# A change to a kernel

A Trainium2 kernel in Tile for eight cores. Each change is traced through the code before it is run; then its result is given, and at the end why.

## The inputs

From the reference program:

~~~python
D_MODEL = 1024
BATCH = 1
SEQ = 1024
DEPTH = 1
GRID_W = 64
CTX_LEN = 256
RET_HEADS = 8
RET_DK = 64
RET_DV = 64
RET_W = RET_HEADS * RET_DK
RET_VW = RET_HEADS * RET_DV
RET_CHUNK = 128
NA_HEADS = 8
NA_DH = 64
NA_W = NA_HEADS * NA_DH
NA_WIN_H = 8
NA_WIN_W = 16
D_FF = 4 * D_MODEL
ROPE_BASE = 10000.0
EPS = 1e-6
NEG_INF = -1e30
IN_COLS = 2 * RET_W + 2 * RET_VW + 3 * NA_W + 2 * D_MODEL
SPLIT_AT = (RET_W, 2 * RET_W, 2 * RET_W + RET_VW, 2 * RET_W + 2 * RET_VW,
            2 * RET_W + 2 * RET_VW + NA_W, 2 * RET_W + 2 * RET_VW + 2 * NA_W,
            2 * RET_W + 2 * RET_VW + 3 * NA_W)
kernel_name = 'hybrid_retention_natten_dit_block'
_drawn_inputs = setup_float32
def setup_float32(seed: int = 0) -> dict:
    key = jax.random.key(0)
    ks = jax.random.split(key, 18)
    def nrm(k, shape, s):
        return jax.random.normal(k, shape, jnp.float32) * s
    base_logit = jnp.asarray(np.log(2.0 ** (5 + np.arange(RET_HEADS)) - 1.0), jnp.float32)
    return {
        'x': nrm(ks[0], (BATCH, SEQ, D_MODEL), 1.0),
        'c': nrm(ks[1], (BATCH, D_MODEL), 1.0),
        'ctx': nrm(ks[2], (BATCH, CTX_LEN, D_MODEL), 1.0),
        'c_ctx': nrm(ks[3], (D_MODEL,), 1.0),
        'w_ada': nrm(ks[4], (DEPTH, D_MODEL, 6 * D_MODEL), 0.5 * D_MODEL ** -0.5),
        'b_ada': nrm(ks[5], (DEPTH, 6 * D_MODEL), 0.02),
        'norm_pre_mix': 1.0 + nrm(ks[6], (DEPTH, D_MODEL), 0.02),
        'norm_post_mix': 1.0 + nrm(ks[7], (DEPTH, D_MODEL), 0.02),
        'norm_pre_ffn': 1.0 + nrm(ks[8], (DEPTH, D_MODEL), 0.02),
        'norm_post_ffn': 1.0 + nrm(ks[9], (DEPTH, D_MODEL), 0.02),
        'w_in': nrm(ks[10], (DEPTH, D_MODEL, IN_COLS), D_MODEL ** -0.5),
        'ret_decay_logit': base_logit[None, None, :] + nrm(ks[11], (DEPTH, 2, RET_HEADS), 0.05),
        'w_ret_out': nrm(ks[12], (DEPTH, RET_VW, D_MODEL), RET_VW ** -0.5),
        'na_rpb': nrm(ks[13], (DEPTH, NA_HEADS, 2 * NA_WIN_H - 1, 2 * NA_WIN_W - 1), 0.02),
        'w_na_out': nrm(ks[14], (DEPTH, NA_W, D_MODEL), NA_W ** -0.5),
        'w_o': nrm(ks[15], (DEPTH, D_MODEL, D_MODEL), D_MODEL ** -0.5),
        'w_ff1': nrm(ks[16], (DEPTH, D_MODEL, D_FF), D_MODEL ** -0.5),
        'w_ff2': nrm(ks[17], (DEPTH, D_FF, D_MODEL), D_FF ** -0.5),
    }
def setup_float32(seed=0):
    import zlib
    import numpy as np
    out = dict(_drawn_inputs(seed))
    spreads = {}
    factors = {'norm_pre_mix': 4.958,
     'norm_post_mix': 22.74,
     'norm_pre_ffn': 30.889,
     'norm_post_ffn': 32.518,
     'na_rpb': 30.199}
    for name, (base, spread) in spreads.items():
        noise = np.random.default_rng([zlib.crc32(name.encode()), seed]).standard_normal(out[name].shape)
        drawn = base * np.exp(spread * noise) if base else spread * noise
        out[name] = __import__('jax').numpy.asarray(drawn.astype(out[name].dtype))
    for name, factor in factors.items():
        out[name] = (out[name] * factor).astype(out[name].dtype)
    return out
def setup_inputs():
    return {k: jnp.asarray(v).astype(jnp.bfloat16) for k, v in setup_float32(0).items()}
~~~

## The kernel

This version passes the check below. Parts that the changes do not touch are left out, as marked.

~~~python
import numpy as np
import ml_dtypes
import concourse.bass as bass
from concourse import mybir
BF = mybir.dt.bfloat16
F32 = mybir.dt.float32
ACTF = mybir.ActivationFunctionType
ALU = mybir.AluOpType
AX = mybir.AxisListType
GROUPS = [list(range(8))]
# ... lines 11 to 16 stand in the diff
    "w1_0": 0,
    "w1_1": 8192,
    "fin": 16384,
    "w1_2": 16384,
    "w1_3": 24576,
    "wf": 24576,
    "wc": 31744,
    "w1_4": 32768,
    "wgf": 36864,
# ... lines 26 to 33 left out
    "osq": 51200,
    "qq": 51200,
    "on": 53248,
    "R": 54272,
    "Rb": 56320,
    "ckw": 57344,
# ... lines 40 to 47 left out
    "qst": 65536,
    "x1": 67584,
    "kst": 67584,
    "x2": 69632,
    "tk": 16384,
# ... lines 53 to 55 left out
    "qk": 74752,
    "x5": 75776,
    "kw": 77824,
# ... lines 59 to 61 left out
    "qfb": 81920,
# ... lines 63 to 67 left out
    "gs": 86016,
# ... lines 69 to 71 left out
    "xT": 98304,
    "w2_11": 106496,
    "w2_12": 114688,
    "w7": 114688,
    "wg": 122880,
    "w2_13": 122880,
    "xcT": 126976,
# ... lines 79 to 99 left out
def _tables():
    idx = np.arange(P)
    tok = np.arange(1024)
    inv = 10000.0 ** (-np.arange(0, 32, 2, dtype=np.float32) / 32.0)
    row = (tok // 64).astype(np.float32)
    col = (tok % 64).astype(np.float32)
    ang = np.concatenate([row[:, None] * inv, col[:, None] * inv], axis=-1)
# ... lines 107 to 114 stand in the diff
    jr = np.stack([127 - idx, idx], 1).astype(np.float32)
    cr = np.stack([255 - idx, idx, 127 - idx, idx + 128], 1).astype(np.float32)
    c = idx % 64
    kc = np.arange(64)
    c0 = np.clip(c - 8, 0, 48)
# ... lines 120 to 130 stand in the diff
    x = ins["x"][0]
    w_in = ins["w_in"][0].rearrange("(k p) f -> p k f", p=P)
    w_in4 = w_in[:, :, 0:3584].rearrange("p k (s h) -> p k s h", h=512)
    w_ada = ins["w_ada"][0].rearrange("(k p) f -> p k f", p=P)
    out = outs[0][0]
    pid = nc.sync.partition_id()
# ... lines 137 to 140 left out
    with (
# ... lines 142 to 144 left out
        tc.sbuf_pool(name="work", bufs=2) as wk,
        tc.psum_pool(name="psum", bufs=2) as pp,
    ):
        def T(name, shape, dt):
            return mp.tile(shape, dt, name=name, offset=OFF[name])
        def big():
            return pp.tile([P, 1024], F32, name="big", tag="big")
        def mm():
            return pp.tile([P, 512], F32, name="mm", tag="mm")
        def tp():
            return pp.tile([P, 8, P], BF, name="tp", tag="tp")
        def flat(ap):
            return ap.rearrange("p a b -> p (a b)")
        cb = p.tile([P, cb_np.shape[1]], BF, name="cb")
        cf = p.tile([P, cf_np.shape[1]], F32, name="cf")
        identt = p.tile([P, P], BF, name="ident")
# ... lines 161 to 167 stand in the diff
        m2 = p.tile([P, 8, 4], F32, name="m2")
        G = p.tile([P, 8, 256], BF, name="G")
        yT = p.tile([P, 8, P], BF, name="yT")
        cc_cm = tc.collective(replica_groups=GROUPS, shared_outs=[ag1[:], m2[:], G[:], yT[:]], sems=4)
        cc = cc_cm.__enter__()
        def send(i, dst, src, **kw):
            return cc.remote_dma_broadcast_einops(dst, src, remote_sem=cc.sems[i], **kw)
        def recv(i, inc, dst):
            return cc.wait_inc(cc.sems[i], inc, acquire=[dst])
# ... lines 177 to 184 left out
        lg = p.tile([P, 2], BF, name="lg")
        nc.scalar.dma_start(out=lg[:], in_=ins["ret_decay_logit"].rearrange("a b c -> a (b c)").partition_broadcast(P).rearrange("p a b -> p (a b)"))
        rp = T("rp", [16, P], BF)
        ones = p.tile([P, P], BF, name="ones")
        nc.gpsimd.memset(ones[:], 1.0)
        nc.gpsimd.memset(rp[:], 0.0)
        neghalf = p.tile([P, 8], F32, name="neghalf")
        nc.gpsimd.memset(neghalf[:], -0.5)
        nc.scalar.dma_start(out=rp[1:16, 48:79], in_=ins["na_rpb"][0, 0])
        xt = []
        def loadx(i):
            t = T(f"x{i}" if i < 8 else f"c{i - 8}", [P, 1024], BF)
            nc.sync.dma_start(out=t[:], in_=x[i * P:(i + 1) * P, :] if i < 8 else ins["ctx"][0][(i - 8) * P:(i - 7) * P, :])
            xt.append(t)
        w7 = T("w7", [P, 8, 7, 64], BF)
        def loadw(slot, s):
            return nc.sync.dma_start(out=w7[:, :, slot, :], in_=w_in4[:, :, s, bass.ds(pid * 64, 64)])
# ... lines 202 to 205 left out
        nc.scalar.activation(out=warm[:], in_=ones[:, 0:1], func=ACTF.Tanh)
        pv = tp()
        nc.tensor.transpose(pv[:, 0, 0:40], v1[:], ident[0:40, 0:40])
        vc = p.tile([P, 40], F32, name="vc")
        nc.vector.tensor_copy(vc[:], pv[:, 0, 0:40])
        th = p.tile([P, 16], F32, name="th")
        nc.scalar.activation(out=th[:], in_=vc[:, 0:16], func=ACTF.Tanh, scale=0.5)
        nc.vector.tensor_scalar(out=th[:], in0=th[:], scalar1=0.5, scalar2=0.5, op0=ALU.mult, op1=ALU.add)
        sil = p.tile([P, 16], F32, name="sil")
        nc.vector.tensor_tensor(out=sil[:], in0=th[:], in1=vc[:, 0:16], op=ALU.mult)
        sl = p.tile([P, 4, 8], BF, name="sl")
# ... lines 217 to 222 stand in the diff
                nc.tensor.matmul(pa[:, 4 * j:4 * j + 4], lhsT=wada1[:, k, j * P:(j + 1) * P], rhs=sl[:, :, k], start=(k == 0), stop=(k == 7))
        pas = p.tile([P, 8], F32, name="pas")
        nc.vector.tensor_copy(pas[:], pa[:, 0:8])
        pav = pas[:].rearrange("p (j l) -> p j l", l=4)
        am = p.tile([P, 2, 2], F32, name="am")
# ... lines 228 to 233 stand in the diff
            loadx(i)
        loadw(0, 4)
        loadw(1, 5)
# ... lines 237 to 242 stand in the diff
        nc.sync.dma_start(out=wg[:], in_=w_in[:, :, bass.ds(pid * 256 + 3584, 256)])
        v2 = T("v2", [28, P], BF)
        nc.sync.dma_start(out=v2[24:28, :], in_=ins["b_ada"][0][bass.ds(pid * 512 + 2048, 512)].rearrange("(k p) -> k p", p=P))
        for j, nm in enumerate(("norm_post_mix", "norm_pre_ffn", "norm_post_ffn")):
            nc.sync.dma_start(out=v2[8 * j:8 * j + 8, :], in_=ins[nm][0].rearrange("(k p) -> k p", p=P))
        wada2 = T("wada2", [P, 8, 512], BF)
# ... lines 249 to 259 left out
        def paced(dma):
            if len(pace) > 1:
                after(dma, pace[-2])
            pace.append(dma)
# ... lines 264 to 283 left out
        xT = T("xT", [P, 8, 1024], BF)
        xcT = T("xcT", [P, 8, 256], BF)
        tk = T("tk", [P, 8, 5, 64], BF)
        wf = T("wf", [P, 8, 7, 64], BF)
        wc = T("wc", [P, 8, 5, 64], BF)
        wgf = T("wgf", [P, 8, 256], BF)
        bb = p.tile([P, 320], BF, name="bb")
        def xprep(i):
            pt = tp()
            for b in range(8):
                nc.tensor.transpose(pt[:, b, :], xt[i][:, b * P:(b + 1) * P], ident)
            nc.vector.tensor_copy(xT[:, :, i * P:(i + 1) * P] if i < 8 else xcT[:, :, (i - 8) * P:(i - 7) * P], pt[:])
            sq = wk.tile([P, 1024], BF, name="sq", tag="sq")
            nc.scalar.activation(out=sq[:], in_=xt[i][:], func=ACTF.Square, scale=1.0 / 32, accum_out=ssx[:, i:i + 1])
            nc.gpsimd.tensor_scalar(out=rsx[:, i:i + 1], in0=ssx[:, i:i + 1], scalar1=1e-6, scalar2=None, op0=ALU.add)
            nc.gpsimd.tensor_tensor(out=rsx[:, i:i + 1], in0=rsx[:, i:i + 1], in1=neghalf[:, 0:1], op=ALU.pow)
        def tokproj(t):
            ps = mm()
# ... lines 302 to 307 stand in the diff
        nc.vector.tensor_tensor(out=m1[:].rearrange("p l g -> p g l"), in0=ag1[:].rearrange("p r (j l) -> p (r j) l", l=2),
                                in1=vc[:, 24:40].unsqueeze(2).to_broadcast([P, 16, 2]), op=ALU.add)
        nc.vector.scalar_tensor_tensor(out=amul[:], in0=m1[:, :, 8:16], scalar=1.0, in1=vc[:, 16:24].unsqueeze(1).to_broadcast([P, 2, 8]), op0=ALU.add, op1=ALU.mult)
        nc.vector.tensor_copy(shb[:], m1[:, :, 0:8])
        for k in range(8):
            nc.vector.tensor_scalar(out=wf[:, k, 2:7, :], in0=w7[:, k, 2:7, :], scalar1=amul[:, 0, k:k + 1], scalar2=None, op0=ALU.mult)
        pb = mm()
        for k in range(8):
            nc.tensor.matmul(pb[:, 0:320], lhsT=shb[:, 0, k:k + 1].to_broadcast([P, P]), rhs=flat(w7[:, k, 2:7, :]), start=(k == 0), stop=(k == 7))
        xprep(0)
# ... lines 318 to 345 stand in the diff
        bt = p.tile([P, 2], F32, name="bt")
        nc.vector.tensor_copy(bt[:], pbt[:, 0:2])
        bq = p.tile([64, 1], F32, name="bq")
        nc.vector.tensor_scalar(out=bq[:], in0=bt[0:64, 0:1], scalar1=-0.125, scalar2=None, op0=ALU.mult)
        pbc = mm()
        for k in range(8):
            nc.tensor.matmul(pbc[:, 0:192], lhsT=shb[:, 1, k:k + 1].to_broadcast([P, P]), rhs=flat(w7[:, k, 2:5, :]), start=(k == 0), stop=(k == 7))
        bbc = p.tile([P, 192], BF, name="bbc")
        nc.scalar.copy(out=bbc[:], in_=pbc[:, 0:192])
        rhl = p.tile([P, 2, 10], BF, name="rhl")
        nc.vector.tensor_copy(rhl[:, 0, :], rsx[:])
        nc.vector.tensor_tensor(out=rhl[:, 1, :], in0=rsx[:], in1=rhl[:, 0, :], op=ALU.subtract)
        prs = tp()
# ... lines 359 to 438 stand in the diff
        bbg = p.tile([P, 256], BF, name="bbg")
        nc.scalar.copy(out=bbg[:], in_=pbg[:, 0:256])
        nb = T("nb", [P, 15, 64], BF)
        nc.vector.scalar_tensor_tensor(out=nb[:], in0=rt[:], scalar=-1.0, in1=cm.unsqueeze(1).to_broadcast([P, 15, 64]), op0=ALU.mult, op1=ALU.add)
        nbias = {}
        def edge_table(t, e0):
            te = T(f"nbe{t}", [P, 12, 64], BF)
            nc.gpsimd.tensor_copy(te[:, 0:8, :], nb[:, e0:e0 + 8, :])
            nc.gpsimd.memset(te[:, 8:12, :], 0.0)
            nbias[t] = te
        edge_table(0, 7)
        edge_table(1, 5)
# ... lines 451 to 458 left out
        pv2 = tp()
        nc.tensor.transpose(pv2[:, 0, 0:28], v2[:], ident[0:28, 0:28])
        gv = p.tile([P, 28], F32, name="gv")
        nc.vector.tensor_copy(gv[:], pv2[:, 0, 0:28])
        pa2 = mm()
# ... lines 464 to 468 left out
        nc.vector.tensor_tensor(out=am2[:], in0=pa2v[:, :, 0], in1=gv[:, 24:28], op=ALU.add)
        nc.vector.tensor_tensor(out=am2[:], in0=am2[:], in1=pa2v[:, :, 1], op=ALU.add)
        nM = send(1, m2[:], am2[:], repeat="R p c -> S p R c")
        loadw2(1, 2)
        loadw2(1, 3)
        ycat = T("ycat", [P, 8, P], BF)
        gs = T("gs", [P, 8, 256], BF)
        def gates(t):
            ps = mm()
            for k in range(8):
                nc.tensor.matmul(ps[:, 0:256], lhsT=xT[:, k, t * P:(t + 1) * P], rhs=wgf[:, k, :], start=(k == 0), stop=(k == 7))
            gp = wk.tile([P, 256], BF, name="gp", tag="gp")
            nc.vector.scalar_tensor_tensor(out=gp[:], in0=ps[:, 0:256], scalar=rsx[:, t:t + 1], in1=bbg[:], op0=ALU.mult, op1=ALU.add)
            nc.scalar.activation(out=gs[:, t, :], in_=gp[:], func=ACTF.Tanh, scale=0.5)
        nap = {}
        def na_scores(t):
            edge = t in (0, 1, 6, 7)
            k0 = P * (0 if t < 2 else (4 if t >= 6 else t - 2))
            nl = 512 if edge else 640
            w = nl + 256
            q_ = qst[:, t * P:(t + 1) * P]
            S = big()
            nc.tensor.matmul(S[:, 0:512], lhsT=q_, rhs=kst[:, k0:k0 + 512], start=True, stop=True)
            if not edge:
                nc.tensor.matmul(S[:, 512:640], lhsT=q_, rhs=kst[:, k0 + 512:k0 + 640], start=True, stop=True)
            nc.tensor.matmul(S[:, nl:w], lhsT=q_, rhs=kcst[:], start=True, stop=True)
            sb = wk.tile([P, 896], F32, name="sb", tag="sb")
            mn = wk.tile([P, 1], F32, name="mn", tag="mn")
            nc.vector.tensor_tensor_reduce(out=sb[:, 0:w], in0=S[:, 0:w], in1=flat(nbias[t][:])[:, 0:w],
                                           scale=1.0, scalar=3e38, op0=ALU.add, op1=ALU.min, accum_out=mn[:])
            pr = wk.tile([P, 896], BF, name="pr", tag="pr")
            sm = wk.tile([P, 1], F32, name="sm", tag="sm")
            nc.scalar.activation(out=pr[:, 0:w], in_=sb[:, 0:w], func=ACTF.Exp, scale=-1.0, bias=mn[:, 0:1], accum_out=sm[:])
            nap[t] = (pr, sm, w // P, k0 // P)
        def na_transpose(t):
            pr, sm, nblk, base = nap[t]
            pt = tp()
            for j in range(nblk):
                nc.tensor.transpose(pt[:, j, :], pr[:, j * P:(j + 1) * P], ident)
            prT = wk.tile([P, 7, P], BF, name="prT", tag="prT")
            if t % 2 == 0:
                nc.vector.tensor_copy(prT[:, 0:nblk, :], pt[:, 0:nblk, :])
            else:
                nc.scalar.copy(out=prT[:, 0:nblk, :], in_=pt[:, 0:nblk, :])
            nap[t] += (prT,)
        def na_values(t):
            pr, sm, nblk, base, prT = nap[t]
            rc = wk.tile([P, 1], F32, name="rc", tag="rc")
            nc.vector.reciprocal(out=rc[:], in_=sm[:])
            on_ = mm()
            for j in range(nblk):
# ... lines 520 to 545 stand in the diff
        R = T("R", [P, 8, 64], F32)
        nc.vector.tensor_copy(R[0:64, 0, :], pst[0:64, 0:64])
        nc.vector.tensor_copy(R[64:128, 7, :], pst[64:128, 0:64])
# ... lines 549 to 569 stand in the diff
            nc.tensor.matmul(po[:, c * 64:(c + 1) * 64], lhsT=qfb[:, c, :], rhs=Rb[:, c, :], start=False, stop=True)
        osq = T("osq", [P, 8, 64], F32)
        nc.scalar.activation(out=osq[:], in_=po[:].rearrange("p (c e) -> p c e", e=64), func=ACTF.Square, scale=0.25)
        on = T("on", [P, 8, 64], BF)
# ... lines 574 to 629 stand in the diff
        yps = big()
# ... lines 631 to 637 stand in the diff
                nc.tensor.matmul(pN2[:, 0:256], lhsT=yT[64:128, h, :], rhs=wm[64:128, h, s], start=(h == 0), stop=(h == 7))
            ma = wk.tile([P, 256], BF, name="ma", tag="pr")
            nc.vector.scalar_tensor_tensor(out=ma[:], in0=Gf[:, s], scalar=1.0, in1=pR[:, 0:256], op0=ALU.add, op1=ALU.mult)
# ... lines 641 to 651 stand in the diff
                    nc.tensor.matmul(yps[:, s], lhsT=mT[:, k, :], rhs=wo[:, k, s], start=(k == 0), stop=(k == 7))
        def tp2():
# ... lines 654 to 665 stand in the diff
            nc.gpsimd.tensor_scalar(out=v[:], in0=ss[:, 0:1], scalar1=ss[:, 1:2], scalar2=1e-6, op0=ALU.add, op1=ALU.add)
            nc.gpsimd.tensor_tensor(out=o[:], in0=v[:], in1=neghalf[:, 0:1], op=ALU.pow)
        def square(src, s, acc):
            sq2 = wk.tile([P, 512], BF, name="sq2", tag="sw")
            nc.scalar.activation(out=sq2[:, 0:s.stop - s.start], in_=src[:, s], func=ACTF.Square, scale=1.0 / 32, accum_out=acc)
        H = [slice(0, 512), slice(512, 1024)]
# ... lines 672 to 676 left out
        for n in range(2):
            square(yps, H[n], ssy[:, n:n + 1])
            nc.vector.tensor_tensor(out=zt[:, H[n]], in0=yps[:, H[n]], in1=GT[0][:, H[n]], op=ALU.mult)
        rstd(rsy, ssy, "y")
        for n in range(2):
            nc.vector.scalar_tensor_tensor(out=x1[:, H[n]], in0=zt[:, H[n]], scalar=rsy[:, 0:1], in1=xown[:, H[n]], op0=ALU.mult, op1=ALU.add)
# ... lines 683 to 685 left out
        nc.vector.tensor_scalar(out=dz[:], in0=ident, scalar1=rsz[:, 0:1], scalar2=None, op0=ALU.mult)
        h2T = T("h2T", [P, 8, P], BF)
        pz = big()
        for b in range(8):
            nc.tensor.matmul(pz[:, b * P:(b + 1) * P], lhsT=x1[:, b * P:(b + 1) * P], rhs=dz[:], start=True, stop=True)
        for b in range(8):
            s = slice(b * P, (b + 1) * P)
            if b % 2 == 0:
                nc.vector.tensor_scalar(out=h2T[:, b, :], in0=pz[:, s], scalar1=amul2[:, b:b + 1], scalar2=m2f[:, 8 + b:9 + b], op0=ALU.mult, op1=ALU.add)
            else:
                nc.scalar.activation(out=h2T[:, b, :], in_=pz[:, s], func=ACTF.Identity, scale=amul2[:, b:b + 1], bias=m2f[:, 8 + b:9 + b])
        hid = []
        for q in range(8):
            ps = mm()
            for j in range(4):
                for k in range(8):
                    nc.tensor.matmul(ps[:, j * P:(j + 1) * P], lhsT=w1[q][:, k, j * P:(j + 1) * P], rhs=h2T[:, k, :], start=(k == 0), stop=(k == 7))
            r = wk.tile([P, 512], BF, name="r", tag="pr")
            nc.scalar.activation(out=r[:], in_=ps[:], func=ACTF.Relu)
            h_ = T(f"hid{q}", [P, 4, P], BF)
            nc.vector.tensor_tensor(out=flat(h_[:]), in0=r[:], in1=r[:], op=ALU.mult)
            hid.append(h_)
# ... lines 708 to 710 left out
        for i, s in enumerate((slice(0, 512), slice(512, 768), slice(768, 1024))):
            y2 = mm()
# ... lines 713 to 717 left out
            square(y2, slice(0, w), ss2[:, i:i + 1])
            nc.vector.tensor_tensor(out=zt[:, s], in0=y2[:, 0:w], in1=GT[1][:, s], op=ALU.mult)
            if i == 1:
                nc.gpsimd.tensor_tensor(out=ss2[:, 0:1], in0=ss2[:, 0:1], in1=ss2[:, 1:2], op=ALU.add)
        rstd(rs2, ss2[:, 0:3:2], "f")
        every = T("every", [P, 8, 1024], BF)
        with tc.collective(replica_groups=GROUPS, shared_outs=[every[:]], sems=1) as cc:
            for n in range(2):
                nc.vector.scalar_tensor_tensor(out=fin[:, H[n]], in0=zt[:, H[n]], scalar=rs2[:, 0:1], in1=x1[:, H[n]], op0=ALU.mult, op1=ALU.add)
            n_ = cc.remote_dma_broadcast_einops(every[:], fin[:], remote_sem=cc.sems[0], repeat="R p c -> S p R c")
# ... lines 728 to 730 left out
~~~

## The check

Each version is built for the chip and then run in the instruction-level simulator with its race detector on. The run must end, and the outputs must be finite and agree with the reference within bounds. A version can fail by a data race, a semaphore race, a deadlock, NaN or inf, wrong values, a read of memory that it has not written, or a refusal by the build. The simulator fills memory that was never written with NaN and refuses most reads of bytes that still belong to an earlier tile. Tile gives a tile its slot at its first write; tiles of one tag take their slots in the order in which the code first writes them, while other ready work may be reordered; a deadlock over slots is found when the kernel is built. The race detector takes semaphore waits and drains, with what follows from them, as order. Queue order serves between TensorE's matmuls and transposes, except in the row-tile case below; on another engine it does not order a compute instruction's write after an earlier compute instruction's read, whatever the distance. It also counts as data races, when nothing orders them, two engines on one PSUM bank and 32-partition quadrant, reads included; two matmuls from different row tiles of one tiling mode into one bank and quadrant; and two Pool instructions in which different Q7 cores both read or both write the same 16 partitions, the cores being counted from each operand's start partition. A wait on an engine's compute instruction covers its earlier compute instructions. Most reads of SBUF or PSUM bytes last written under another tensor's name are refused, padding included.

## Change 1, to the kernel above

~~~diff
--- before.py
+++ after.py
@@ -11,6 +11,7 @@
 P = 128
 BIG = 1e30
 OFF = {
+    "rbs": 51200,
     "ycat": 57856,
     "D": 49152,
     "every": 0,
@@ -107,8 +108,8 @@
     cos, sin = np.cos(ang), np.sin(ang)
     cosd = np.concatenate([cos, cos], -1).reshape(8, P, 64).transpose(1, 0, 2).reshape(P, 512)
     sind = np.concatenate([-sin, sin], -1).reshape(8, P, 64).transpose(1, 0, 2).reshape(P, 512)
-    mask = ((idx[:, None] % 10 == np.arange(10)[None, :]) & (idx[:, None] < 20)).astype(np.float32)
-    cb = np.concatenate([cosd, sind, mask], 1).astype(ml_dtypes.bfloat16)
+    cb = np.concatenate([cosd, sind], 1).astype(ml_dtypes.bfloat16)
+    sel = np.repeat((np.arange(20)[:, None] % 10 == np.arange(10)[None, :]), P, 1).astype(ml_dtypes.bfloat16)
     A = np.maximum(idx[None, :] - idx[:, None], 0).astype(np.float32)
     B = np.maximum(idx[:, None] - idx[None, :], 0).astype(np.float32)
     E = np.where(idx[:, None] < 64, idx[None, :] + 1, P - idx[None, :]).astype(np.float32)
@@ -120,11 +121,12 @@
     ok = (kc[None, :] >= c0[:, None]) & (kc[None, :] < c0[:, None] + 16)
     cm = np.where(ok, 0.0, BIG).astype(np.float32)
     cf = np.concatenate([A, B, E, jr, cr, cm], 1).astype(np.float32)
-    return np.eye(P).astype(ml_dtypes.bfloat16), cb, cf
+    return np.eye(P).astype(ml_dtypes.bfloat16), cb, cf, sel
 def kernel(tc, ins, outs):
     nc = tc.nc
-    id_np, cb_np, cf_np = _tables()
+    id_np, cb_np, cf_np, sel_np = _tables()
     id_d = nc.inline_tensor(id_np)
+    sel_d = nc.inline_tensor(sel_np)
     cb_d = nc.inline_tensor(cb_np)
     cf_d = nc.inline_tensor(cf_np)
     pad_d = nc.dram_tensor("rpb_pad", [16, 64, 128], BF)
@@ -161,7 +163,6 @@
         ident = identt[:]
         cosd = cb[:, 0:512].rearrange("p (t h) -> p t h", h=64)
         sind = cb[:, 512:1024].rearrange("p (t h) -> p t h", h=64)
-        mask = cb[0:20, 1024:1034]
         tA, tB, tE = cf[:, 0:128], cf[:, 128:256], cf[:, 256:384]
         jr, cr, cm = cf[:, 384:386], cf[:, 386:390], cf[:, 390:454]
         ag1 = p.tile([P, 8, 4], F32, name="ag1")
@@ -217,6 +218,14 @@
         silv = sil[:].rearrange("p (l k) -> p l k", l=2)
         nc.vector.tensor_copy(sl[:, 0:2, :], silv)
         nc.vector.tensor_tensor(out=sl[:, 2:4, :], in0=silv, in1=sl[:, 0:2, :], op=ALU.subtract)
+        lf = p.tile([P, 2], F32, name="lf")
+        ax = p.tile([P, 2], F32, name="ax")
+        u = p.tile([P, 2], F32, name="u")
+        nc.scalar.activation(out=ax[:], in_=lg[:], func=ACTF.Abs)
+        nc.scalar.activation(out=u[:], in_=ax[:], func=ACTF.Exp, scale=-1.0)
+        nc.vector.tensor_scalar(out=u[:], in0=u[:], scalar1=1.0, scalar2=None, op0=ALU.add)
+        nc.scalar.activation(out=ax[:], in_=u[:], func=ACTF.Ln)
+        nc.vector.tensor_scalar(out=lf[:], in0=lg[:], scalar1=0.0, scalar2=None, op0=ALU.min)
         pa = mm()
         for j in range(2):
             for k in range(8):
@@ -228,6 +237,18 @@
         am_ = nc.vector.tensor_tensor(out=am[:], in0=pav[:, :, 0:2], in1=pav[:, :, 2:4], op=ALU.add)
         n_ = send(0, ag1[:], flat(am[:]), repeat="R p c -> S p R c")
         recv(0, n_, ag1[:])
+        lv = p.tile([P, 1], F32, name="lv")
+        ln8 = p.tile([P, 1], F32, name="ln8")
+        tmp = p.tile([P, P], F32, name="mtmp")
+        dmask = p.tile([P, P], BF, name="dmask")
+        qdec = p.tile([P, P], BF, name="qdec")
+        g128 = p.tile([P, 1], F32, name="g128")
+        kd = p.tile([P, 6], F32, name="kd")
+        kde = p.tile([P, 6], F32, name="kde")
+        nc.vector.memset(ln8[:], float(-np.log(8.0)))
+        nc.vector.tensor_tensor(out=lf[:], in0=lf[:], in1=ax[:], op=ALU.subtract)
+        nc.vector.tensor_copy(lv[0:64, :], lf[0:64, 0:1])
+        nc.vector.tensor_copy(lv[64:128, :], lf[64:128, 1:2])
         after(loadw(5, 0), am_)
         loadw(6, 3)
         for i in range(4):
@@ -237,6 +258,8 @@
         nc.sync.dma_start(out=cb[:], in_=cb_d[:])
         for i in range(4, 10):
             loadx(i)
+        sel = T("D", [20, 10, P], BF)
+        nc.sync.dma_start(out=flat(sel[:]), in_=sel_d[:])
         nc.sync.dma_start(out=cf[:], in_=cf_d[:])
         nc.sync.dma_start(out=pad_d[:], in_=rp[:].unsqueeze(1).to_broadcast([16, 64, P]))
         wg = T("wg", [P, 8, 256], BF)
@@ -302,6 +325,38 @@
             for k in range(8):
                 nc.tensor.matmul(ps[:, 0:320], lhsT=xT[:, k, t * P:(t + 1) * P], rhs=flat(wf[:, k, 2:7, :]), start=(k == 0), stop=(k == 7))
             nc.vector.scalar_tensor_tensor(out=flat(tk[:, t]), in0=ps[:, 0:320], scalar=rsx[:, t:t + 1], in1=bb[:], op0=ALU.mult, op1=ALU.add)
+        qst = T("qst", [P, 1024], BF)
+        kst = T("kst", [P, 1024], BF)
+        kcst = p.tile([P, 256], BF, name="kcst")
+        sg = p.tile([P, 8, 64], BF, name="sg")
+        tg = wk.tile([P, 8, 64], BF, name="tg", tag="sw")
+        qk = T("qk", [P, 8, 3, 64], BF)
+        kw = T("kw", [P, 8, 2, 64], BF)
+        def rope(hf):
+            s = slice(hf * 4, hf * 4 + 4)
+            sw = wk.tile([P, 4, 2, 64], BF, name="sw", tag="sw")
+            for h0, h1 in ((0, 32), (32, 0)):
+                nc.vector.tensor_tensor(out=sw[:, :, :, h0:h0 + 32], in0=tk[:, s, 0:4:3, h1:h1 + 32],
+                                        in1=sind[:, s, h0:h0 + 32].unsqueeze(2).to_broadcast([P, 4, 2, 32]), op=ALU.mult)
+            nc.vector.tensor_tensor(out=qk[:, s, 0:2], in0=tk[:, s, 0:4:3, :], in1=cosd[:, s].unsqueeze(2).to_broadcast([P, 4, 2, 64]), op=ALU.mult)
+            nc.vector.tensor_tensor(out=qk[:, s, 0:2], in0=qk[:, s, 0:2], in1=sw[:], op=ALU.add)
+            nc.scalar.copy(out=qk[:, s, 2], in_=qk[:, s, 1])
+        def qkproj(n):
+            w = 512 if n < 2 else 256
+            ps = mm()
+            for k in range(8):
+                nc.tensor.matmul(ps[:, 0:w], lhsT=flat((wf if n < 2 else wc)[:, k, 0:2, :]),
+                                 rhs=xT[:, k, n * 512:(n + 1) * 512] if n < 2 else xcT[:, k, :], start=(k == 0), stop=(k == 7))
+            tt = wk.tile([P, 512], F32, name="tt", tag="sb")
+            nc.vector.tensor_tensor(out=tt[:, 0:w], in0=ps[:, 0:w], in1=rbs[:, n * 512:n * 512 + w], op=ALU.mult)
+            kd_ = kst[:, n * 512:(n + 1) * 512] if n < 2 else kcst[:]
+            l = n // 2
+            nc.scalar.activation(out=kd_[64:128], in_=tt[64:128, 0:w], func=ACTF.Identity, bias=bt[64:128, l:l + 1])
+            if n < 2:
+                s = slice(n * 512, (n + 1) * 512)
+                nc.scalar.activation(out=qst[0:64, s], in_=tt[0:64, :], func=ACTF.Identity, scale=-0.125, bias=bq[:, 0:1])
+                nc.gpsimd.tensor_copy(qst[64:128, s], qst[0:64, s])
+            nc.vector.scalar_tensor_tensor(out=kd_[0:64], in0=tt[64:128, 0:w], scalar=bt[64:128, l:l + 1], in1=kd_[64:128], op0=ALU.add, op1=ALU.subtract)
         m1 = p.tile([P, 2, 16], F32, name="m1")
         amul = p.tile([P, 2, 8], F32, name="amul")
         shb = p.tile([P, 2, 8], BF, name="shb")
@@ -318,28 +373,27 @@
         nc.scalar.copy(out=bb[:], in_=pb[:, 0:320])
         xprep(1)
         tokproj(0)
-        for t in range(2, 6):
+        for t in range(2, 10):
             xprep(t)
-            tokproj(t - 1)
+            if t < 9:
+                tokproj(t - 1)
+            if 4 <= t < 8:
+                for k in range(2 * t - 8, 2 * t - 6):
+                    nc.vector.tensor_scalar(out=wf[:, k, 0:2, :], in0=w7[:, k, 0:2, :], scalar1=amul[:, 0, k:k + 1], scalar2=None, op0=ALU.mult)
+                    nc.vector.tensor_scalar(out=wc[:, k], in0=w7[:, k, 0:5, :], scalar1=amul[:, 1, k:k + 1], scalar2=None, op0=ALU.mult)
+            if t == 6:
+                rope(0)
+        nc.vector.tensor_tensor(out=kd[:, 0:2], in0=jr, in1=lf[:], op=ALU.mult)
+        nc.vector.tensor_tensor(out=kd[:, 2:6].rearrange("p (a b) -> p a b", b=2), in0=cr.rearrange("p (a b) -> p a b", b=2),
+                                in1=lf[:].unsqueeze(1).to_broadcast([P, 2, 2]), op=ALU.mult)
+        nc.scalar.activation(out=kde[:], in_=kd[:], func=ACTF.Exp, bias=ln8[:, 0:1])
+        nc.vector.tensor_scalar(out=tmp[:], in0=tA, scalar1=lf[:, 0:1], scalar2=None, op0=ALU.mult)
+        nc.vector.scalar_tensor_tensor(out=tmp[:], in0=tB, scalar=lf[:, 1:2], in1=tmp[:], op0=ALU.mult, op1=ALU.add)
+        nc.scalar.activation(out=dmask[:], in_=tmp[:], func=ACTF.Exp, bias=ln8[:, 0:1])
+        nc.scalar.activation(out=qdec[:], in_=tE, func=ACTF.Exp, scale=lv[:, 0:1])
+        nc.scalar.activation(out=g128[:], in_=lv[:], func=ACTF.Exp, scale=128.0)
         for k in range(8):
-            nc.vector.tensor_scalar(out=wf[:, k, 0:2, :], in0=w7[:, k, 0:2, :], scalar1=amul[:, 0, k:k + 1], scalar2=None, op0=ALU.mult)
-        xprep(6)
-        tokproj(5)
-        for k in range(8):
-            nc.vector.tensor_scalar(out=wc[:, k], in0=w7[:, k, 0:5, :], scalar1=amul[:, 1, k:k + 1], scalar2=None, op0=ALU.mult)
-        xprep(7)
-        tokproj(6)
-        xprep(8)
-        tokproj(7)
-        xprep(9)
-        lf = p.tile([P, 2], F32, name="lf")
-        ax = p.tile([P, 2], F32, name="ax")
-        u = p.tile([P, 2], F32, name="u")
-        nc.scalar.activation(out=ax[:], in_=lg[:], func=ACTF.Abs)
-        nc.scalar.activation(out=u[:], in_=ax[:], func=ACTF.Exp, scale=-1.0)
-        nc.vector.tensor_scalar(out=u[:], in0=u[:], scalar1=1.0, scalar2=None, op0=ALU.add)
-        nc.scalar.activation(out=ax[:], in_=u[:], func=ACTF.Ln)
-        nc.vector.tensor_scalar(out=lf[:], in0=lg[:], scalar1=0.0, scalar2=None, op0=ALU.min)
+            nc.vector.tensor_scalar(out=wgf[:, k, :], in0=wg[:, k, :], scalar1=amul[:, 0, k:k + 1], scalar2=None, op0=ALU.mult)
         pbt = mm()
         for k in range(8):
             nc.tensor.matmul(pbt[:, 0:2], lhsT=flat(w7[:, k, 0:2, :]), rhs=shb[:, :, k], start=(k == 0), stop=(k == 7))
@@ -359,80 +413,25 @@
         nc.tensor.transpose(prs[0:20, 0, :], flat(rhl[:]), ident)
         rsT = p.tile([20, P], BF, name="rsT")
         nc.vector.tensor_copy(rsT[:], prs[0:20, 0, :])
-        D = T("D", [20, 10, P], BF)
-        nc.vector.tensor_tensor(out=D[:], in0=mask.unsqueeze(2).to_broadcast([20, 10, P]), in1=rsT[:].unsqueeze(1).to_broadcast([20, 10, P]), op=ALU.mult)
-        lv = p.tile([P, 1], F32, name="lv")
-        ln8 = p.tile([P, 1], F32, name="ln8")
-        tmp = p.tile([P, P], F32, name="mtmp")
-        dmask = p.tile([P, P], BF, name="dmask")
-        qdec = p.tile([P, P], BF, name="qdec")
-        g128 = p.tile([P, 1], F32, name="g128")
-        kd = p.tile([P, 6], F32, name="kd")
-        kde = p.tile([P, 6], F32, name="kde")
-        nc.vector.memset(ln8[:], float(-np.log(8.0)))
-        nc.vector.tensor_tensor(out=lf[:], in0=lf[:], in1=ax[:], op=ALU.subtract)
-        nc.vector.tensor_copy(lv[0:64, :], lf[0:64, 0:1])
-        nc.vector.tensor_copy(lv[64:128, :], lf[64:128, 1:2])
-        nc.vector.tensor_tensor(out=kd[:, 0:2], in0=jr, in1=lf[:], op=ALU.mult)
-        nc.vector.tensor_tensor(out=kd[:, 2:6].rearrange("p (a b) -> p a b", b=2), in0=cr.rearrange("p (a b) -> p a b", b=2),
-                                in1=lf[:].unsqueeze(1).to_broadcast([P, 2, 2]), op=ALU.mult)
-        nc.scalar.activation(out=kde[:], in_=kd[:], func=ACTF.Exp, bias=ln8[:, 0:1])
-        nc.vector.tensor_scalar(out=tmp[:], in0=tA, scalar1=lf[:, 0:1], scalar2=None, op0=ALU.mult)
-        nc.vector.scalar_tensor_tensor(out=tmp[:], in0=tB, scalar=lf[:, 1:2], in1=tmp[:], op0=ALU.mult, op1=ALU.add)
-        nc.scalar.activation(out=dmask[:], in_=tmp[:], func=ACTF.Exp, bias=ln8[:, 0:1])
-        nc.scalar.activation(out=qdec[:], in_=tE, func=ACTF.Exp, scale=lv[:, 0:1])
-        nc.scalar.activation(out=g128[:], in_=lv[:], func=ACTF.Exp, scale=128.0)
-        qst = T("qst", [P, 1024], BF)
-        kst = T("kst", [P, 1024], BF)
-        kcst = p.tile([P, 256], BF, name="kcst")
-        sg = p.tile([P, 8, 64], BF, name="sg")
-        tg = wk.tile([P, 8, 64], BF, name="tg", tag="sw")
-        qk = T("qk", [P, 8, 3, 64], BF)
-        kw = T("kw", [P, 8, 2, 64], BF)
-        def rope(hf):
-            s = slice(hf * 4, hf * 4 + 4)
-            sw = wk.tile([P, 4, 2, 64], BF, name="sw", tag="sw")
-            for h0, h1 in ((0, 32), (32, 0)):
-                nc.vector.tensor_tensor(out=sw[:, :, :, h0:h0 + 32], in0=tk[:, s, 0:4:3, h1:h1 + 32],
-                                        in1=sind[:, s, h0:h0 + 32].unsqueeze(2).to_broadcast([P, 4, 2, 32]), op=ALU.mult)
-            nc.vector.tensor_tensor(out=qk[:, s, 0:2], in0=tk[:, s, 0:4:3, :], in1=cosd[:, s].unsqueeze(2).to_broadcast([P, 4, 2, 64]), op=ALU.mult)
-            nc.vector.tensor_tensor(out=qk[:, s, 0:2], in0=qk[:, s, 0:2], in1=sw[:], op=ALU.add)
-            nc.scalar.copy(out=qk[:, s, 2], in_=qk[:, s, 1])
-        def qkproj(n):
-            w = 512 if n < 2 else 256
-            prb = mm()
-            nc.tensor.matmul(prb[:, 0:w], lhsT=ones[0:20, :], rhs=flat(D[:, 4 * n:4 * n + w // P, :]), start=True, stop=True)
-            rb = wk.tile([P, 512], F32, name="rb", tag="sq")
-            nc.scalar.copy(out=rb[:, 0:w], in_=prb[:, 0:w])
-            ps = mm()
-            for k in range(8):
-                nc.tensor.matmul(ps[:, 0:w], lhsT=flat((wf if n < 2 else wc)[:, k, 0:2, :]),
-                                 rhs=xT[:, k, n * 512:(n + 1) * 512] if n < 2 else xcT[:, k, :], start=(k == 0), stop=(k == 7))
-            tt = wk.tile([P, 512], F32, name="tt", tag="sb")
-            nc.vector.tensor_tensor(out=tt[:, 0:w], in0=ps[:, 0:w], in1=rb[:, 0:w], op=ALU.mult)
-            kd_ = kst[:, n * 512:(n + 1) * 512] if n < 2 else kcst[:]
-            l = n // 2
-            nc.scalar.activation(out=kd_[64:128], in_=tt[64:128, 0:w], func=ACTF.Identity, bias=bt[64:128, l:l + 1])
-            if n < 2:
-                s = slice(n * 512, (n + 1) * 512)
-                nc.scalar.activation(out=qst[0:64, s], in_=tt[0:64, :], func=ACTF.Identity, scale=-0.125, bias=bq[:, 0:1])
-                nc.gpsimd.tensor_copy(qst[64:128, s], qst[0:64, s])
-            nc.vector.scalar_tensor_tensor(out=kd_[0:64], in0=tt[64:128, 0:w], scalar=bt[64:128, l:l + 1], in1=kd_[64:128], op0=ALU.add, op1=ALU.subtract)
+        rb = [big(), big()]
+        for t in range(10):
+            nc.tensor.matmul(rb[t // 8][:, t % 8 * P:(t % 8 + 1) * P], lhsT=sel[:, t, :], rhs=rsT[:], start=True, stop=True)
+        rbs = T("rbs", [P, 1280], F32)
+        nc.scalar.copy(out=rbs[:, 0:1024], in_=rb[0][:])
+        nc.scalar.copy(out=rbs[:, 1024:1280], in_=rb[1][:, 0:256])
         qkproj(0)
+        qkproj(1)
         nc.scalar.activation(out=tg[:], in_=tk[:, :, 4, :], func=ACTF.Tanh, scale=0.5)
-        rope(0)
-        qkproj(1)
-        nc.vector.scalar_tensor_tensor(out=sg[:], in0=tg[:], scalar=1.0, in1=tk[:, :, 4, :], op0=ALU.add, op1=ALU.mult)
         rope(1)
         qkproj(2)
+        for j in range(2):
+            nc.vector.tensor_scalar(out=kw[:, :, j, :], in0=qk[:, :, 0, :], scalar1=kde[:, j:j + 1], scalar2=None, op0=ALU.mult)
         ck = p.tile([P, 2, 3, 64], BF, name="ck")
         for t in range(2):
             ps = mm()
             for k in range(8):
                 nc.tensor.matmul(ps[:, 0:192], lhsT=xcT[:, k, t * P:(t + 1) * P], rhs=flat(wc[:, k, 2:5, :]), start=(k == 0), stop=(k == 7))
             nc.vector.scalar_tensor_tensor(out=flat(ck[:, t]), in0=ps[:, 0:192], scalar=rsx[:, 8 + t:9 + t], in1=bbc[:], op0=ALU.mult, op1=ALU.add)
-        for k in range(8):
-            nc.scalar.mul(wgf[:, k, :], wg[:, k, :], amul[:, 0, k:k + 1])
         pbg = mm()
         for k in range(8):
             nc.tensor.matmul(pbg[:, 0:256], lhsT=shb[:, 0, k:k + 1].to_broadcast([P, P]), rhs=wg[:, k, :], start=(k == 0), stop=(k == 7))
@@ -520,26 +519,40 @@
                 vv = tk[:, base + j, 2, :] if j < nblk - 2 else ck[:, j - nblk + 2, 2, :]
                 nc.tensor.matmul(on_[:, 0:64], lhsT=prT[:, j, :], rhs=vv, start=(j == 0), stop=(j == nblk - 1))
             nc.vector.tensor_scalar(out=ycat[:, t, 64:128], in0=on_[:, 0:64], scalar1=rc[:, 0:1], scalar2=None, op0=ALU.mult)
+        m2f = m2[:].rearrange("p r j -> p (r j)")
+        amul2 = p.tile([P, 8], F32, name="amul2")
+        gg = p.tile([P, 2, 8], F32, name="gg")
+        GT = [p.tile([P, 1024], BF, name=f"gt{j}") for j in range(2)]
+        dg = []
+        def second_modulation():
+            nc.vector.scalar_tensor_tensor(out=amul2[:], in0=m2f[:, 16:24], scalar=1.0, in1=gv[:, 8:16], op0=ALU.add, op1=ALU.mult)
+            nc.vector.tensor_tensor(out=gg[:, 0, :], in0=m2f[:, 0:8], in1=gv[:, 0:8], op=ALU.mult)
+            nc.vector.tensor_tensor(out=gg[:, 1, :], in0=m2f[:, 24:32], in1=gv[:, 16:24], op=ALU.mult)
+        def gate_diag(j):
+            dg.append(wk.tile([P, 8, P], BF, name="dg", tag="sq"))
+            for b in range(8):
+                nc.vector.tensor_scalar(out=dg[j][:, b, :], in0=ident, scalar1=gg[:, j, b:b + 1], scalar2=None, op0=ALU.mult)
+        def gate_rows(j):
+            for n in range(2):
+                ps = mm()
+                nc.tensor.matmul(ps[:], lhsT=ones[:], rhs=flat(dg[j][:, 4 * n:4 * n + 4, :]), start=True, stop=True)
+                nc.scalar.copy(out=GT[j][:, n * 512:(n + 1) * 512], in_=ps[:])
         qT = T("qT", [64, 8, P], BF)
         qfb = T("qfb", [P, 8, P], BF)
         kT = T("kT", [64, 8, P], BF)
+        ckw = T("ckw", [P, 2, 2, 64], BF)
+        for t in range(2):
+            for j in range(2):
+                nc.vector.tensor_scalar(out=ckw[:, t, j, :], in0=ck[:, t, 0, :], scalar1=kde[:, 2 + 2 * t + j:3 + 2 * t + j], scalar2=None, op0=ALU.mult)
         pk = tp()
         for c in range(8):
             nc.tensor.transpose(pk[0:64, c, :], qk[:, c, 0, :], ident)
         nc.scalar.copy(out=kT[:], in_=pk[0:64])
-        for j in range(2):
-            nc.vector.tensor_scalar(out=kw[:, :, j, :], in0=qk[:, :, 0, :], scalar1=kde[:, j:j + 1], scalar2=None, op0=ALU.mult)
-        ckw = T("ckw", [P, 2, 2, 64], BF)
-        for t in range(2):
-            for j in range(2):
-                nc.vector.tensor_scalar(out=ckw[:, t, j, :], in0=ck[:, t, 0, :], scalar1=kde[:, 2 + 2 * t + j:3 + 2 * t + j], scalar2=None, op0=ALU.mult)
         pq = tp()
         for c in range(8):
             nc.tensor.transpose(pq[:, c, :], flat(qk[:, c, 1:3, :]), ident)
         nc.scalar.copy(out=qT[:], in_=pq[0:64])
-        nc.vector.tensor_tensor(out=qfb[:], in0=pq[:], in1=qdec[:].unsqueeze(1).to_broadcast([P, 8, P]), op=ALU.mult)
         na_scores(0)
-        gates(0)
         pst = mm()
         for t in range(2):
             nc.tensor.matmul(pst[:, 0:64], lhsT=flat(ckw[:, t]), rhs=ck[:, t, 1, :], start=(t == 0), stop=(t == 1))
@@ -549,21 +562,24 @@
         pss = mm()
         for c in range(8):
             nc.tensor.matmul(pss[:, c * 64:(c + 1) * 64], lhsT=flat(kw[:, c]), rhs=tk[:, c, 1, :], start=True, stop=True)
+        na_scores(1)
+        nc.vector.tensor_tensor(out=qfb[:], in0=pq[:], in1=qdec[:].unsqueeze(1).to_broadcast([P, 8, P]), op=ALU.mult)
         for c in range(1, 8):
             nc.vector.scalar_tensor_tensor(out=R[0:64, c, :], in0=R[0:64, c - 1, :], scalar=g128[0:64, 0:1], in1=pss[0:64, (c - 1) * 64:c * 64], op0=ALU.mult, op1=ALU.add)
             d = 7 - c
             nc.vector.scalar_tensor_tensor(out=R[64:128, d, :], in0=R[64:128, d + 1, :], scalar=g128[64:128, 0:1], in1=pss[64:128, (d + 1) * 64:(d + 2) * 64], op0=ALU.mult, op1=ALU.add)
         Rb = T("Rb", [P, 8, 64], BF)
         nc.scalar.copy(out=Rb[:], in_=R[:])
-        na_scores(1)
         At = T("At", [P, 8, P], BF)
         for h in range(2):
             pA = mm()
             for c in range(4):
                 nc.tensor.matmul(pA[:, c * P:(c + 1) * P], lhsT=kT[:, 4 * h + c, :], rhs=qT[:, 4 * h + c, :], start=True, stop=True)
             nc.vector.tensor_tensor(out=At[:, 4 * h:4 * h + 4], in0=pA[:].rearrange("p (c i) -> p c i", i=P), in1=dmask[:].unsqueeze(1).to_broadcast([P, 4, P]), op=ALU.mult)
-        gates(1)
         na_transpose(0)
+        gates(0)
+        na_scores(2)
+        na_values(0)
         po = mm()
         for c in range(8):
             nc.tensor.matmul(po[:, c * 64:(c + 1) * 64], lhsT=At[:, c, :], rhs=tk[:, c, 1, :], start=True, stop=False)
@@ -574,56 +590,51 @@
         ors = p.tile([P, 8], F32, name="ors")
         oss = p.tile([P, 8], F32, name="oss")
         nc.vector.tensor_copy(on[:], po[:].rearrange("p (c e) -> p c e", e=64))
-        nc.vector.tensor_reduce(out=oss[:], in_=osq[:], axis=AX.X, op=ALU.add)
-        nc.gpsimd.tensor_scalar(out=ors[:], in0=oss[:], scalar1=4e-6, scalar2=None, op0=ALU.add)
-        nc.gpsimd.tensor_tensor(out=ors[:], in0=ors[:], in1=neghalf[:], op=ALU.pow)
         nc.gpsimd.tensor_tensor(out=sg[:], in0=sg[:], in1=on[:], op=ALU.mult)
-        edge_table(6, 3)
-        edge_table(7, 1)
-        recv(1, nM, m2[:])
-        na_scores(2)
-        na_values(0)
-        nc.vector.tensor_tensor(out=ycat[:, :, 0:64], in0=sg[:], in1=ors[:].unsqueeze(2).to_broadcast([P, 8, 64]), op=ALU.mult)
         for t in range(1, 8):
-            if t < 7:
-                gates(t + 1)
             na_transpose(t)
             if t < 6:
                 na_scores(t + 2)
+            if t == 1:
+                nc.vector.tensor_reduce(out=oss[:], in_=osq[:], axis=AX.X, op=ALU.add)
+                nc.gpsimd.tensor_scalar(out=ors[:], in0=oss[:], scalar1=4e-6, scalar2=None, op0=ALU.add)
+                nc.gpsimd.tensor_tensor(out=ors[:], in0=ors[:], in1=neghalf[:], op=ALU.pow)
+                edge_table(6, 3)
+                edge_table(7, 1)
+                recv(1, nM, m2[:])
+            if t == 3:
+                nc.vector.tensor_tensor(out=ycat[:, :, 0:64], in0=sg[:], in1=ors[:].unsqueeze(2).to_broadcast([P, 8, 64]), op=ALU.mult)
+            if t < 7:
+                gates(t)
+            else:
+                py = tp()
+                for c in range(6):
+                    nc.tensor.transpose(py[:, c, :], ycat[:, c, :], ident)
+                nc.vector.tensor_copy(ysb[:, 0:6], py[:, 0:6])
+                gates(7)
+            if t == 4:
+                second_modulation()
+            if t in (5, 6):
+                gate_diag(t - 5)
+            if t == 6:
+                ysb = wk.tile([P, 8, P], BF, name="ysb", tag="sb")
             na_values(t)
-            if t == 6:
-                nG = send(2, G[:], gs[:], rearrange="R p S c -> S p R c")
-        py = tp()
-        for t in range(8):
-            nc.tensor.transpose(py[:, t, :], ycat[:, t, :], ident)
-        ysb = wk.tile([P, 8, P], BF, name="ysb", tag="sb")
-        y_ = nc.vector.tensor_copy(ysb[:], py[:])
+        py2 = tp()
+        for t in range(6, 8):
+            nc.tensor.transpose(py2[:, t, :], ycat[:, t, :], ident)
+        y_ = nc.vector.tensor_copy(ysb[:, 6:8], py2[:, 6:8])
         nY = send(3, yT[:], ysb[:], rearrange="R p S c -> S p R c")
+        nG = send(2, G[:], gs[:], rearrange="R p S c -> S p R c")
+        recv(3, nY, yT[:])
         recv(2, nG, G[:])
-        recv(3, nY, yT[:])
         cc_cm.__exit__(None, None, None)
         after(loadw1(2), y_)
         for i in range(3, 8):
             loadw1(i)
         for n, q in ((0, 0), (0, 1), (0, 2), (0, 3), (1, 0), (1, 1)):
             loadw2(n, q)
-        m2f = m2[:].rearrange("p r j -> p (r j)")
-        amul2 = p.tile([P, 8], F32, name="amul2")
-        nc.vector.scalar_tensor_tensor(out=amul2[:], in0=m2f[:, 16:24], scalar=1.0, in1=gv[:, 8:16], op0=ALU.add, op1=ALU.mult)
-        gg = p.tile([P, 2, 8], F32, name="gg")
-        nc.vector.tensor_tensor(out=gg[:, 0, :], in0=m2f[:, 0:8], in1=gv[:, 0:8], op=ALU.mult)
-        nc.vector.tensor_tensor(out=gg[:, 1, :], in0=m2f[:, 24:32], in1=gv[:, 16:24], op=ALU.mult)
-        GT = []
-        for j in range(2):
-            dg = wk.tile([P, 8, P], BF, name="dg", tag="sq")
-            for b in range(8):
-                nc.vector.tensor_scalar(out=dg[:, b, :], in0=ident, scalar1=gg[:, j, b:b + 1], scalar2=None, op0=ALU.mult)
-            gt = p.tile([P, 1024], BF, name=f"gt{j}")
-            for n in range(2):
-                ps = mm()
-                nc.tensor.matmul(ps[:], lhsT=ones[:], rhs=flat(dg[:, 4 * n:4 * n + 4, :]), start=True, stop=True)
-                nc.scalar.copy(out=gt[:, n * 512:(n + 1) * 512], in_=ps[:])
-            GT.append(gt)
+        gate_rows(0)
+        gate_rows(1)
         Gf = flat(G[:])
         mt = wk.tile([P, 1024], BF, name="mt", tag="sq")
         mT = wk.tile([P, 8, P], BF, name="mT", tag="sq")
@@ -631,7 +642,6 @@
         def merge(q):
             s = slice(q * 256, (q + 1) * 256)
             pR = mm()
-            pN = pR[:, 256:512]
             pN2 = tp2()
             for h in range(8):
                 nc.tensor.matmul(pR[:, 0:256], lhsT=yT[0:64, h, :], rhs=wm[0:64, h, s], start=(h == 0), stop=(h == 7))
@@ -641,11 +651,12 @@
             mb = wk.tile([P, 256], BF, name="mb", tag="prT")
             nc.vector.scalar_tensor_tensor(out=mb[:], in0=Gf[:, 1024 + q * 256:1024 + (q + 1) * 256], scalar=1.0, in1=pN2[:, 0:256], op0=ALU.add, op1=ALU.mult)
             nc.vector.tensor_tensor(out=mt[:, s], in0=ma[:], in1=mb[:], op=ALU.add)
-        def merge_out(q):
+        def merge_t(q):
             pt = tp()
             for b in range(2):
                 nc.tensor.transpose(pt[:, b, :], mt[:, (q * 2 + b) * P:(q * 2 + b + 1) * P], ident)
             nc.scalar.mul(mT[:, q * 2:q * 2 + 2, :], pt[:, 0:2, :], 0.5)
+        def merge_o(q):
             for k in range(2 * q, 2 * q + 2):
                 for n in range(2):
                     s = slice(n * 512, (n + 1) * 512)
@@ -654,12 +665,16 @@
             return pp.tile([P, 1024], F32, name="big", tag="big")
         merge(0)
         merge(1)
-        merge_out(0)
+        merge_t(0)
         merge(2)
-        merge_out(1)
+        merge_t(1)
+        merge_o(0)
         merge(3)
-        merge_out(2)
-        merge_out(3)
+        merge_t(2)
+        merge_o(1)
+        merge_t(3)
+        merge_o(2)
+        merge_o(3)
         zt = T("zt", [P, 1024], F32)
         def rstd(o, ss, tag):
             v = p.tile([P, 1], F32, name="v" + tag)
~~~

### Trace

1. The hunks, in order:
   - OFF gains `"rbs": 51200`.
   - `_tables` drops the mask columns and returns `sel`, a [20, 1280] table. `kernel` makes `sel_d`, and the `mask` view goes.
   - `lf`, `ax`, `u` and the Abs/Exp/Ln chain move ahead of `pa`.
   - `lv`, `ln8`, `tmp`, `dmask`, `qdec`, `g128`, `kd`, `kde` and the `lf` subtraction move behind `recv(0, ...)`.
   - `sel = T("D", [20, 10, P], BF)` is loaded by a sync DMA.
   - `qst`, `kst`, `kcst`, `sg`, `tg`, `qk`, `kw`, `rope` and `qkproj` are defined earlier. `qkproj` reads `rbs` in place of its own `rb`.
   - The xprep loop becomes `range(2, 10)`, with weight scaling and `rope(0)` inside. `wgf` scaling moves to VectorE.
   - The D product goes. Two `big()` tiles take ten matmuls and are copied to `rbs`. The qkproj/rope/sg sequence is rewritten and `kw` scaling moves up.
   - Modulation and gate code become functions, of which `second_modulation` and `gate_diag` are called inside the t loop. `ckw`, `qfb`, `gates` and `na_scores(1)` are reordered.
   - The tail splits `py` into `py`/`py2`, and the sends and receives swap order.
   - `merge_out` splits into `merge_t` and `merge_o`, and the unused `pN` goes.

2. Does the new table give the same broadcast? `lhsT=sel[:, t, :]` is [20, 128] and `rhs=rsT[:]` is [20, 128]. Output column n of block t is the sum over k with k%10 == t of rsT[k, n], that is hi plus lo of `rsx` for tile t. For t=0 the rows are 0 and 10, for t=7 rows 7 and 17, for t=9 rows 9 and 19. `flat(rhl[:])` orders rows as (hi/lo, tile), which matches. `rbs[:, n * 512:n * 512 + w]` takes 0:512, 512:1024 and 1024:1280. The values hold.

3. PSUM: `rb = [big(), big()]` fills both `big` slots, four banks. Blocks t=0..3 lie in one bank and 4..7 in the next; 8 and 9 lie in the second tile. Each matmul is start and stop on its own columns. A later start clears bits but not data, as the Trainium skill's PSUM page states, and nothing accumulates afterwards. The two ScalarE copies release the slots before `na_scores(0)`.

4. Bytes: `D` is 10*128*2 = 2560 bytes, 49152..51712. `rbs` is 5120 bytes, 51200..56320. They share 512 bytes, holding `sel[:, 8]` and `sel[:, 9]`. Can the first `rbs` copy overwrite these before matmuls t=8 and 9? `rbs` takes its place at its first write, after D is released by its last reader, matmul t=9, and all ten matmuls stand before that copy. No cycle arises, since the matmuls write `rb` and do not need `rbs`. `R` at 54272, `osq` at 51200 and `on` at 53248 are first written after `qkproj(2)`, the last reader of `rbs`; `Rb` begins at 56320 exactly. Other holders of 49152 are in omitted OFF lines and decide nothing here.

5. The xprep loop: t=2 gives `tokproj(1)`, t=6 gives `tokproj(5)`, t=8 gives `tokproj(7)`, and t=9 gives none. Scaling runs for t=4..7 with k = 0,1 then 2,3, 4,5 and 6,7, so all eight k are covered before `qkproj`. `rope(0)` at t=6 reads `tk` slots 0..3, written by `tokproj(0..3)`. `qk` spans 74752..77824 and meets x5 at 75776, whose `xprep(5)` precedes `rope(0)`. That placement is sound.

6. The decay chain: `lf` is min(lg, 0), then `ax` is subtracted before `lv` and `kd` read it. `ln8` is memset before its use as a bias. `jr`, `cr`, `tA` come from `cf`, whose DMA is issued before. No read runs ahead of its writer.

7. Tag `sw` has two slots: `rope(0)`'s `sw`, then `tg` at its Tanh, then `rope(1)`'s `sw`. Who reads `tg`? In the passing version the reader is `nc.vector.scalar_tensor_tensor(out=sg[:], in0=tg[:], scalar=1.0, in1=tk[:, :, 4, :], op0=ALU.add, op1=ALU.mult)`. That line carries a minus sign, and its place between `qkproj` and `rope(1)` has no replacement.

8. Is the `sg` product added elsewhere? The added lines that name `sg` are `sg = p.tile([P, 8, 64], BF, name="sg")` and, under `if t == 3`, `in0=sg[:]` for `ycat`. The kept line is `nc.gpsimd.tensor_tensor(out=sg[:], in0=sg[:], in1=on[:], op=ALU.mult)`. The lines added after `qkproj(2)` write `kw`; `rope` writes `sw` and `qk`; `second_modulation`, `gate_diag` and `gate_rows` write `amul2`, `gg`, `dg` and `GT`. Omitted lines are untouched by the change, and the passing code's visible producer of `sg` was the deleted one.

9. Consequence: the GpSimd multiply reads all 8*64 elements of `sg` on every partition, and no instruction has written that tile. The instruction is itself `sg`'s first write, so the slot can exist by then, but the operand read is of bytes never written under that name. If left to run as NaN, it would pass at t=3 into `ycat[:, :, 0:64]`, then `ysb`, `yT` and all outputs. The read comes first on every schedule.

10. The t loop: at t=7 `py` transposes `ycat[:, 0:6]`, written by `na_values(0..5)` and by the t=3 product. `py2` takes 6 and 7 after `na_values(7)`. `ysb` (tag `sb`) is first written after the last `sb`, from `na_scores(7)` at t=5. `dg` takes both `sq` slots at t=5 and 6, and `gate_rows` frees them before `mt` and `mT` are written. `m2` is received at t=1 and read at t=4.

11. Exchange: semaphore 3 pairs with `nY` and semaphore 2 with `nG`, each waited with its own count. Swapping the order changes no count. `merge_t(q)` precedes `merge_o(q)` for each q, so `mT` is complete for the k range read.

12. Weighing: the rewrites of the broadcast, the loop and the tail trace cleanly. The lost `sg` producer is certain on every schedule and is met at the GpSimd multiply, ahead of any output. The forecast is a refused read of memory never written. NaN further on is the next likeliest name for the same fault.

Verdict before the run: it reads memory that it has not written, or goes out of bounds (chance of passing: 3 in 100).

### Result

The version read memory that it had not written, or went out of bounds.

~~~text
concourse.bass_interp.WorkerFailure: Worker process crashed during simulation: 1 (exit code 1), 2 (exit code 1), 3 (exit code 1), 4 (exit code 1), 5 (exit code 1), 6 (exit code 1), 7 (exit code 1), 8 (exit code 1)
Worker 1 raised RuntimeError: Attempt to read data for sbuf tensor sg_267 (id: 70) accessed memory that's uninitialized
(The other workers' errors are in this exception's `raised`, and on stderr.)
~~~

## Trying a fix

Steps 7 to 9 found this fault: `sg_267` in worker 1's message is the tile `sg`, whose producing product was deleted. Placing it directly behind the `tg` Tanh supplies the tile before the GpSimd multiply and frees the `sw` slot. No other printed producer is missing.

~~~diff
--- before.py
+++ after.py
@@ -423,4 +423,5 @@
         qkproj(1)
         nc.scalar.activation(out=tg[:], in_=tk[:, :, 4, :], func=ACTF.Tanh, scale=0.5)
+        nc.vector.scalar_tensor_tensor(out=sg[:], in0=tg[:], scalar=1.0, in1=tk[:, :, 4, :], op0=ALU.add, op1=ALU.mult)
         rope(1)
         qkproj(2)
~~~

All eight `tk` blocks and `tg` are written before the restored product, which fills all 512 elements per partition. `sg` has its own slot, so no bytes are added, and the two `sw` slots rotate without a cycle. The values return to those of the passing kernel. A second fault could hide behind the crash, in the `D` and `rbs` overlap or the reordered sends, but those trace cleanly. Chance of passing: 88 in 100.

The patched version passed the check.

The run confirms that the product was the only thing this check found missing; the patched version was not run on a chip. The patch cures the fault: `sg` gets its values back from `tg` and `tk`, and the rest of the change stays. It takes back one deletion. The restored product is not what frees the `sw` slot, as the try put it: it adds a reader to `tg`, whose slot without that reader is free after the Tanh. By the code, the line could also stand behind `rope(1)` or `qkproj(2)`, a placement that no run tested.

## Why change 1 failed

A tile must be written before it is read; declaring it fills nothing. The rule comes from the check. Before the change, the product on VectorE stood between `qkproj(1)` and `rope(1)`, and the Pool multiply by `on` waited for it through `sg`.

A chip's result would be harmed: by the code, `ycat[:, :, 0:64]` would be built from whatever SBUF held instead of the gate, and the retention half would be wrong. Not run.

The trace in hindsight. The forecast was right. Steps 7 and 8 decided it: the removed producer has no replacement among the added lines, and step 9 names the multiply as first reader. Step 4 set aside left-out OFF lines and step 8 left-out code; the patched version passed with both unchanged. The failing run settles the open name of the fault: a refused read, before any NaN.

To carry over. When a change moves or rewrites a long run of lines, list every removed line that writes a tile and find its replacement before the first remaining read; here a tile still declared and read had lost its producer.
